# Issue order of the first weight chunk's low-part split and the first prompt tile's normalisation on VectorE

A Trainium2 kernel in Tile, reviewed for correctness before it was run.

## The reference

~~~python
import math
import jax, jax.numpy as jnp
from jax import lax
import numpy as np
D_MODEL = 1024
BATCH = 1
SEQ = 1024
DEPTH = 1
DEC_BATCH = 1
DEC_SEQ = 32
PAST_LEN = 128
CHUNK = 64
Q_BLOCK = 128
N_MEM = 256
EPS = 1e-6
DA_HEADS = 4
DA_HEAD_DIM = D_MODEL // 16
DA_VDIM = 2 * DA_HEAD_DIM
DA_QK = DA_HEADS * 2 * DA_HEAD_DIM
DA_WIDTH = DA_HEADS * DA_VDIM
ROPE_THETA = 500000.0
ROT_DIM = DA_HEAD_DIM // 4
LRU_WIDTH = D_MODEL // 4
LRU_BLOCKS = 4
LRU_BLOCK = LRU_WIDTH // LRU_BLOCKS
CONV_W = 4
LRU_C = 8.0
MX_HEADS = 4
MX_HEAD_DIM = D_MODEL // 16
MX_WIDTH = MX_HEADS * MX_HEAD_DIM
MIX_WIDTH = DA_WIDTH + LRU_WIDTH + MX_WIDTH
IN_SIZES = (DA_QK, DA_QK, DA_WIDTH, DA_WIDTH, LRU_WIDTH, LRU_WIDTH, MX_WIDTH, MX_WIDTH)
IN_WIDTH = 2 * DA_QK + 2 * DA_WIDTH + 2 * LRU_WIDTH + 2 * MX_WIDTH
kernel_name = "hybrid_diffattn_rglru_memxattn_stream_step"
def rms_norm(x, g):
    xf = x.astype(jnp.float32)
    y = xf * lax.rsqrt(jnp.mean(xf * xf, axis=-1, keepdims=True) + EPS)
    return (y * g.astype(jnp.float32)).astype(x.dtype)
def rope(x, pos):
    half = ROT_DIM // 2
    inv = ROPE_THETA ** (-jnp.arange(0, ROT_DIM, 2, dtype=jnp.float32) / ROT_DIM)
    ang = pos.astype(jnp.float32)[:, None] * inv[None, :]
    shape = (1, pos.shape[0]) + (1,) * (x.ndim - 3) + (half,)
    cos = jnp.cos(ang).reshape(shape)
    sin = jnp.sin(ang).reshape(shape)
    xr = x[..., :ROT_DIM].astype(jnp.float32)
    x1, x2 = xr[..., :half], xr[..., half:]
    rot = jnp.concatenate([x1 * cos - x2 * sin, x2 * cos + x1 * sin], axis=-1).astype(x.dtype)
    return jnp.concatenate([rot, x[..., ROT_DIM:]], axis=-1)
def split_cols(t, sizes):
    idx, acc = [], 0
    for s in sizes[:-1]:
        acc += s
        idx.append(acc)
    return jnp.split(t, idx, axis=-1)
def diff_attend(q, k, v, q_pos, k_pos, lam):
    s = jnp.einsum('bqhcd,bkhcd->bhcqk', q, k).astype(jnp.float32) * (DA_HEAD_DIM ** -0.5)
    mask = (k_pos[None, :] // CHUNK) <= (q_pos[:, None] // CHUNK)
    s = jnp.where(mask[None, None, None], s, jnp.float32(-1e30))
    p = jax.nn.softmax(s, axis=-1)
    w = p[:, :, 0] - lam * p[:, :, 1]
    return jnp.einsum('bhqk,bkhe->bqhe', w.astype(v.dtype), v)
def lru_branch(xb, conv_buf, h0, conv_w, conv_b, w_a, b_a, w_x, b_x, lru_lambda):
    B, T, W = xb.shape
    xp = jnp.concatenate([conv_buf.astype(xb.dtype), xb], axis=1)
    xc = conv_b
    for j in range(CONV_W):
        xc = xc + xp[:, j:j + T] * conv_w[j]
    new_buf = xp[:, -(CONV_W - 1):]
    xbk = xc.reshape(B, T, LRU_BLOCKS, LRU_BLOCK)
    r = jax.nn.sigmoid(jnp.einsum('btni,nij->btnj', xbk, w_a).reshape(B, T, W) + b_a)
    i = jax.nn.sigmoid(jnp.einsum('btni,nij->btnj', xbk, w_x).reshape(B, T, W) + b_x)
    log_a = -LRU_C * r.astype(jnp.float32) * jax.nn.softplus(-lru_lambda.astype(jnp.float32))
    a = jnp.exp(log_a)
    b = jnp.sqrt(-jnp.expm1(2.0 * log_a)) * (i * xc).astype(jnp.float32)
    def combine(e, l):
        return (e[0] * l[0], l[0] * e[1] + l[1])
    a_cum, h = lax.associative_scan(combine, (a, b), axis=1)
    h = h + a_cum * h0.astype(jnp.float32)[:, None, :]
    return h.astype(xb.dtype), new_buf, h[:, -1].astype(xb.dtype)
def mem_kv(mem, mem_norm_g, w_mem_kv, mx_k_norm_g):
    B, N, _ = mem.shape
    kv = rms_norm(mem, mem_norm_g) @ w_mem_kv
    k, v = split_cols(kv, (MX_WIDTH, MX_WIDTH))
    k = rms_norm(k.reshape(B, N, MX_HEADS, MX_HEAD_DIM), mx_k_norm_g)
    return k, v.reshape(B, N, MX_HEADS, MX_HEAD_DIM)
def layer(x, q_pos, past_k, past_v, conv_buf, h0, m_k, m_v, p, lambda_init, blocked):
    B, T, _ = x.shape
    hn = rms_norm(x, p['norm_g'])
    proj = hn @ p['w_in']
    dq, dk, dv, dg, lx, lg, mq, mg = split_cols(proj, IN_SIZES)
    q = rope(rms_norm(dq.reshape(B, T, DA_HEADS, 2, DA_HEAD_DIM), p['da_q_norm_g']), q_pos)
    k_new = rope(rms_norm(dk.reshape(B, T, DA_HEADS, 2, DA_HEAD_DIM), p['da_k_norm_g']), q_pos)
    v_new = dv.reshape(B, T, DA_HEADS, DA_VDIM)
    if past_k is None:
        k_all, v_all, k_pos = k_new, v_new, q_pos
    else:
        k_all = jnp.concatenate([past_k.astype(k_new.dtype), k_new], axis=1)
        v_all = jnp.concatenate([past_v.astype(v_new.dtype), v_new], axis=1)
        k_pos = jnp.arange(past_k.shape[1] + T, dtype=jnp.int32)
    f32 = jnp.float32
    lam = (jnp.exp(jnp.sum(p['lambda_q1'].astype(f32) * p['lambda_k1'].astype(f32)))
           - jnp.exp(jnp.sum(p['lambda_q2'].astype(f32) * p['lambda_k2'].astype(f32))) + lambda_init)
    if blocked:
        nb = T // Q_BLOCK
        qb = q.reshape(B, nb, Q_BLOCK, DA_HEADS, 2, DA_HEAD_DIM).transpose(1, 0, 2, 3, 4, 5)
        pb = q_pos.reshape(nb, Q_BLOCK)
        ob = lax.map(lambda a: diff_attend(a[0], k_all, v_all, a[1], k_pos, lam), (qb, pb))
        o = ob.transpose(1, 0, 2, 3, 4).reshape(B, T, DA_HEADS, DA_VDIM)
    else:
        o = diff_attend(q, k_all, v_all, q_pos, k_pos, lam)
    o = rms_norm(o, p['da_subln_g']) * (1.0 - lambda_init)
    out_a = o.reshape(B, T, DA_WIDTH) * jax.nn.silu(dg)
    hl, new_buf, h_last = lru_branch(lx, conv_buf, h0, p['lru_conv_w'], p['lru_conv_b'], p['lru_w_a'],
                                     p['lru_b_a'], p['lru_w_x'], p['lru_b_x'], p['lru_lambda'])
    out_b = hl * jax.nn.silu(lg)
    qm = rms_norm(mq.reshape(B, T, MX_HEADS, MX_HEAD_DIM), p['mx_q_norm_g'])
    sm = jnp.einsum('bqhd,bkhd->bhqk', qm, m_k.astype(qm.dtype)).astype(f32) * (MX_HEAD_DIM ** -0.5)
    pm = jax.nn.softmax(sm, axis=-1)
    om = jnp.einsum('bhqk,bkhd->bqhd', pm.astype(qm.dtype), m_v.astype(qm.dtype)).reshape(B, T, MX_WIDTH)
    out_c = om * jax.nn.silu(mg)
    y = x + jnp.concatenate([out_a, out_b, out_c], axis=-1) @ p['w_out']
    return y, k_new, v_new, new_buf, h_last
def setup_inputs(seed: int = 0) -> dict:
    key = jax.random.key(seed)
    ks = jax.random.split(key, 40)
    n = lambda i, shape, s=1.0: jax.random.normal(ks[i], shape, jnp.float32) * s
    a8 = jax.random.uniform(ks[39], (DEPTH, LRU_WIDTH), jnp.float32, 0.9, 0.999)
    a0 = a8 ** (1.0 / LRU_C)
    return {
        'x_prompt': n(0, (BATCH, SEQ, D_MODEL)),
        'x_sample': n(1, (DEC_BATCH, DEC_SEQ, D_MODEL)),
        'mem_prompt': n(2, (BATCH, N_MEM, D_MODEL)),
        'cache_diff_k': n(3, (DEPTH, DEC_BATCH, PAST_LEN, DA_HEADS, 2, DA_HEAD_DIM)),
        'cache_diff_v': n(4, (DEPTH, DEC_BATCH, PAST_LEN, DA_HEADS, DA_VDIM)),
        'cache_mem_k': n(5, (DEPTH, DEC_BATCH, N_MEM, MX_HEADS, MX_HEAD_DIM)),
        'cache_mem_v': n(6, (DEPTH, DEC_BATCH, N_MEM, MX_HEADS, MX_HEAD_DIM)),
        'state_lru_conv': n(7, (DEPTH, DEC_BATCH, CONV_W - 1, LRU_WIDTH)),
        'state_lru_h': n(8, (DEPTH, DEC_BATCH, LRU_WIDTH)),
        'norm_g': 1.0 + n(9, (DEPTH, D_MODEL), 0.02),
        'w_in': n(10, (DEPTH, D_MODEL, IN_WIDTH), D_MODEL ** -0.5),
        'da_q_norm_g': 1.0 + n(11, (DEPTH, DA_HEAD_DIM), 0.02),
        'da_k_norm_g': 1.0 + n(12, (DEPTH, DA_HEAD_DIM), 0.02),
        'lambda_q1': n(13, (DEPTH, DA_HEAD_DIM), 0.1),
        'lambda_k1': n(14, (DEPTH, DA_HEAD_DIM), 0.1),
        'lambda_q2': n(15, (DEPTH, DA_HEAD_DIM), 0.1),
        'lambda_k2': n(16, (DEPTH, DA_HEAD_DIM), 0.1),
        'da_subln_g': 1.0 + n(17, (DEPTH, DA_VDIM), 0.02),
        'lru_conv_w': n(18, (DEPTH, CONV_W, LRU_WIDTH), CONV_W ** -0.5),
        'lru_conv_b': n(19, (DEPTH, LRU_WIDTH), 0.01),
        'lru_w_a': n(20, (DEPTH, LRU_BLOCKS, LRU_BLOCK, LRU_BLOCK), LRU_BLOCK ** -0.5),
        'lru_b_a': n(21, (DEPTH, LRU_WIDTH), 0.01),
        'lru_w_x': n(22, (DEPTH, LRU_BLOCKS, LRU_BLOCK, LRU_BLOCK), LRU_BLOCK ** -0.5),
        'lru_b_x': n(23, (DEPTH, LRU_WIDTH), 0.01),
        'lru_lambda': jnp.log(a0) - jnp.log1p(-a0),
        'mem_norm_g': 1.0 + n(24, (DEPTH, D_MODEL), 0.02),
        'w_mem_kv': n(25, (DEPTH, D_MODEL, 2 * MX_WIDTH), D_MODEL ** -0.5),
        'mx_q_norm_g': 1.0 + n(26, (DEPTH, MX_HEAD_DIM), 0.02),
        'mx_k_norm_g': 1.0 + n(27, (DEPTH, MX_HEAD_DIM), 0.02),
        'w_out': n(28, (DEPTH, MIX_WIDTH, D_MODEL), MIX_WIDTH ** -0.5),
    }
def reference(x_prompt, x_sample, mem_prompt, cache_diff_k, cache_diff_v, cache_mem_k, cache_mem_v,
              state_lru_conv, state_lru_h, norm_g, w_in, da_q_norm_g, da_k_norm_g, lambda_q1, lambda_k1,
              lambda_q2, lambda_k2, da_subln_g, lru_conv_w, lru_conv_b, lru_w_a, lru_b_a, lru_w_x, lru_b_x,
              lru_lambda, mem_norm_g, w_mem_kv, mx_q_norm_g, mx_k_norm_g, w_out):
    Bp, Tp, _ = x_prompt.shape
    Bs, Ts, _ = x_sample.shape
    pos_p = jnp.arange(Tp, dtype=jnp.int32)
    pos_s = cache_diff_k.shape[2] + jnp.arange(Ts, dtype=jnp.int32)
    yp, ys = x_prompt, x_sample
    kp_l, vp_l, mkp_l, mvp_l, cp_l, hp_l = [], [], [], [], [], []
    ks_l, vs_l, cs_l, hs_l = [], [], [], []
    for l in range(DEPTH):
        p = dict(norm_g=norm_g[l], w_in=w_in[l], da_q_norm_g=da_q_norm_g[l], da_k_norm_g=da_k_norm_g[l],
                 lambda_q1=lambda_q1[l], lambda_k1=lambda_k1[l], lambda_q2=lambda_q2[l], lambda_k2=lambda_k2[l],
                 da_subln_g=da_subln_g[l], lru_conv_w=lru_conv_w[l], lru_conv_b=lru_conv_b[l],
                 lru_w_a=lru_w_a[l], lru_b_a=lru_b_a[l], lru_w_x=lru_w_x[l], lru_b_x=lru_b_x[l],
                 lru_lambda=lru_lambda[l], mx_q_norm_g=mx_q_norm_g[l], w_out=w_out[l])
        lambda_init = 0.8 - 0.6 * math.exp(-0.3 * l)
        mk_p, mv_p = mem_kv(mem_prompt, mem_norm_g[l], w_mem_kv[l], mx_k_norm_g[l])
        zbuf = jnp.zeros((Bp, CONV_W - 1, LRU_WIDTH), yp.dtype)
        zh = jnp.zeros((Bp, LRU_WIDTH), yp.dtype)
        yp, k_p, v_p, c_p, h_p = layer(yp, pos_p, None, None, zbuf, zh, mk_p, mv_p, p, lambda_init,
                                       Tp > Q_BLOCK and Tp % Q_BLOCK == 0)
        ys, k_s, v_s, c_s, h_s = layer(ys, pos_s, cache_diff_k[l], cache_diff_v[l], state_lru_conv[l],
                                       state_lru_h[l], cache_mem_k[l], cache_mem_v[l], p, lambda_init, False)
        kp_l.append(k_p); vp_l.append(v_p); mkp_l.append(mk_p); mvp_l.append(mv_p)
        cp_l.append(c_p); hp_l.append(h_p)
        ks_l.append(k_s); vs_l.append(v_s); cs_l.append(c_s); hs_l.append(h_s)
    return (yp, ys,
            jnp.stack(kp_l), jnp.stack(vp_l), jnp.stack(mkp_l), jnp.stack(mvp_l),
            jnp.stack(cp_l), jnp.stack(hp_l),
            jnp.stack(ks_l), jnp.stack(vs_l), jnp.stack(cs_l), jnp.stack(hs_l))
_first_inputs = setup_inputs
def setup_inputs(seed=0):
    import zlib
    import numpy as np
    out = dict(_first_inputs(seed))
    spreads = {}
    factors = {'norm_g': 2.772,
     'da_q_norm_g': 8.0,
     'da_k_norm_g': 3.118,
     'lambda_q1': 3.257,
     'lambda_k1': 4.928,
     'lambda_q2': 3.209,
     'lambda_k2': 4.438,
     'da_subln_g': 22.693,
     'lru_b_a': 35.099,
     'lru_b_x': 24.344,
     'mem_norm_g': 2.844,
     'mx_q_norm_g': 22.256,
     'mx_k_norm_g': 2.726,
     'lru_conv_b': 2.765}
    for name, (base, spread) in spreads.items():
        noise = np.random.default_rng([zlib.crc32(name.encode()), seed]).standard_normal(out[name].shape)
        drawn = base * np.exp(spread * noise) if base else spread * noise
        out[name] = __import__('jax').numpy.asarray(drawn.astype(out[name].dtype))
    for name, factor in factors.items():
        out[name] = (out[name] * factor).astype(out[name].dtype)
    return out
_narrow_inputs = setup_inputs
def setup_inputs(seed=0):
    out = dict(_narrow_inputs(seed))
    wider = {'da_subln_g': 3.14, 'mem_norm_g': 3.2, 'mx_q_norm_g': 5.19, 'mx_k_norm_g': 3.07}
    for name, times in wider.items():
        mean = out[name].mean()
        out[name] = (mean + times * (out[name] - mean)).astype(out[name].dtype)
    return out
_drawn_inputs = setup_inputs
def setup_inputs(seed=0):
    import zlib
    import numpy as np
    out = dict(_drawn_inputs(seed))
    spreads = {}
    factors = {}
    for name, (base, spread) in spreads.items():
        noise = np.random.default_rng([zlib.crc32(name.encode()), seed]).standard_normal(out[name].shape)
        drawn = base * np.exp(spread * noise) if base else spread * noise
        out[name] = __import__('jax').numpy.asarray(drawn.astype(out[name].dtype))
    for name, factor in factors.items():
        out[name] = (out[name] * factor).astype(out[name].dtype)
    return out
~~~

## The kernel before

This version passed the check below.

Parts that the change does not touch are left out, as marked.

~~~python
from contextlib import ExitStack
import concourse.bass as bass
import concourse.tile as tile
from concourse import mybir
from concourse.masks import make_identity
F32 = mybir.dt.float32
F32R = mybir.dt.float32r
AF = mybir.ActivationFunctionType
ALU = mybir.AluOpType
AX = mybir.AxisListType
PSUM = bass.MemoryType.PSUM
DRAM = bass.MemoryType.DRAM
P = 128
T = 1024
NS = 32
TT = T + NS
D = 1024
KT = D // P
NT = T // P
EPS = 1e-6
LAMBDA_INIT = 0.2
NEG = -1e30
E_CONST = 2.718281828459045
_ROWS = (("norm_g", 8), ("mem_norm_g", 8), ("lru_conv_w", 8), ("lru_conv_b", 2), ("lru_b_a", 2), ("lru_b_x", 2),
         ("lru_lambda", 2), ("state_lru_h", 2), ("state_lru_conv", 6), ("da_subln_g", 1))
NR = sum(c for _, c in _ROWS)
_BCAST = ("da_q_norm_g", "da_k_norm_g", "mx_q_norm_g", "mx_k_norm_g", "lambda_q1", "lambda_k1", "lambda_q2",
          "lambda_k2")
ORDER = "h0 lx lg h1 dg0 mk mq h2 h3 dg1".split()
PR = {"att": 6, "consts": 37, "evac": 11, "fetch": 1, "fetch0": 11, "gate": 53, "kq": 27, "lru": 13, "lrus": 58, "lrux": 48, "memc": 33, "meme": 47, "memo": 19, "memp": 48, "mempt": 55, "mems": 3, "mixT": 53, "mixd": 22, "normT": 16, "normT0": 34, "out": 16, "outin": 34, "silu": 18, "split": 56, "split0": 56}
TUNE = {"LAG": 0, "O": 3, "PENALTY": 1283, "S": 6, "acc": 3, "aging": 12, "lanes": 3, "tr": 4, "wACT": 455, "wDVE": 94, "wPE": 11, "wPOOL": 54, "F": 1.07, "M": 200, "twice": 127, "LAG2": 3, "mg0": 0, "mg1": 0, "mg2": 1, "mg3": 2, "mg4": 3}
LEAST = {"acc": 2, "tr": 1, "S": 2, "O": 1}
PE, ACT, DVE, POOL, SP = "PE", "ACT", "DVE", "POOL", "SP"
GET, WAIT, PRIO = "GET", "WAIT", "PRIO"
# ... lines 35 to 60 left out
class Use:
# ... lines 62 to 65 left out
    def rel(self, d, t):
        self.banks.free.append((d, t))
        self.banks.used[self.name] -= 1
class Ring:
    def __init__(self, size):
        self.size, self.pos, self.live = size, 0, []
    def take(self, n):
# ... lines 73 to 76 left out
        for o, e, d in self.live:
            hit = o < end and pos < e or skipped and o < skipped[1] and skipped[0] < e
            if hit:
                if d.d is None:
                    return None
                if d.d.t > t.t:
                    t = d.d
        self.live = [x for x in self.live if not (x[0] < end and pos < x[1])]
        ev = Event()
        self.live.append((pos, end, ev))
        self.pos = end
        return pos, t, ev
class Sched:
    HOP = {(PE, ACT): 200.0, (PE, DVE): 200.0, (DVE, ACT): 130.0, (DVE, POOL): 160.0, (DVE, PE): 230.0,
           (ACT, DVE): 152.0, (ACT, PE): 242.0, (ACT, POOL): 206.0, (POOL, DVE): 60.0, (POOL, PE): 150.0,
           (POOL, ACT): 110.0, (DVE, DVE): 57.0, (POOL, POOL): 102.0, (ACT, ACT): 150.0}
    WINDOW = {PE: TUNE["wPE"], ACT: TUNE["wACT"], DVE: TUNE["wDVE"], POOL: TUNE["wPOOL"], SP: 0.0}
# ... lines 94 to 99 left out
    def spawn(self, gen, prio):
        p = [prio, self.n, gen, None]
        self.n += 1
        self.procs.append(p)
        self._step(p, None)
    def _step(self, p, value):
        try:
            p[3] = p[2].send(value)
            while p[3][0] is PRIO:
                p[0] = p[3][1]
                p[3] = p[2].send(None)
# ... lines 111 to 113 left out
    def _settle(self):
        moved = True
        while moved:
            moved = False
            for p in sorted(self.procs, key=lambda p: (p[0], p[1])):
                r = p[3]
                if r is None:
                    continue
                if r[0] is WAIT and r[1].d is not None:
                    self._step(p, r[1].d)
                    moved = True
                elif r[0] is GET:
                    if not isinstance(r[1], Slots):
                        got = r[1].take(*r[2:])
                        if got is not None:
                            self._step(p, got)
                            moved = True
                    else:
                        n = r[2] if len(r) > 2 else 1
                        if len(r[1].free) >= n:
                            r[1].free.sort(key=lambda d: d.t)
                            got, r[1].free[:] = r[1].free[n - 1], r[1].free[n:]
                            self._step(p, got)
                            moved = True
    def _start(self, op):
        e = op[0]
        t = self.eng[e]
        for d in op[2]:
            t = max(t, d.t + self.HOP.get((d.e, e), 0.0) + (TUNE["M"] if e is PE and d.e is not PE else 0.0))
        return t
    def _ready(self, op):
        return max([0.0] + [d.t + self.HOP.get((d.e, op[0]), 0.0) for d in op[2]])
    def run(self):
        while self.procs:
            self._settle()
            best = {}
            for p in self.procs:
                if p[3][0] in (GET, WAIT):
                    continue
                t = self._start(p[3])
                best.setdefault(p[3][0], []).append((t, p[0], p[1], p))
            if not best:
                if not self.procs:
                    return
                raise RuntimeError("the processes wait for each other: " + str([p[2].__name__ for p in self.procs]))
            if ACT in best:
                best[ACT] = [(t + (TUNE["PENALTY"] if len(p[3]) > 4 and self.table not in p[3][4] else 0.0), a, b, p)
                             for t, a, b, p in best[ACT]]
            e = min(best, key=lambda e: min(best[e])[0])
            lim = min(best[e])[0] + self.WINDOW[e]
            k = TUNE["aging"]
            t, _, _, p = min((c for c in best[e] if c[0] <= lim),
                             key=lambda c: (c[1] if e is PE or not k else self._ready(c[3][3]) + c[1] * k, c[2]))
            op = p[3]
            cost = op[1] * (1.0 if e is PE else TUNE["F"])
            if len(op) > 4 and self.table not in op[4]:
                self.table = op[4][0]
                cost += 1283.0
# ... lines 172 to 177 left out
def c_act(n, ap=0, acc=False, sb=False):
    return (90.0 if sb else 51.0) + 0.833 * n + 93.0 * ap + (93.0 if acc else 0.0)
def c_dve(n, ap=0, fast=False):
    return 68.0 + (0.52 if fast else 1.042) * n + 60.0 * ap
def c_pool(n):
# ... lines 183 to 187 left out
def emit(tc, A, Y):
    nc = tc.nc
    V_, S_, G_, T_, Q_ = nc.vector, nc.scalar, nc.gpsimd, nc.tensor, nc.sync
    class Pool:
        def __init__(self, name, bufs=1, **kw):
            self.side = kw.get("side")
            self.es = ExitStack()
            self.p = self.es.enter_context(tc.tile_pool(name=name, bufs=bufs, **kw))
        def t(self, shape, name, dt=F32, bufs=None, tag=None):
            kw = {} if bufs is None else {"bufs": bufs}
            return self.p.tile(shape, dt, name=name, tag=tag or name, **kw)
        def close(self):
# ... lines 200 to 214 left out
    LO, HI = slice(0, 64), slice(64, P)
# ... lines 216 to 237 left out
    R = {}
# ... lines 239 to 243 left out
    XH = xT.t([P, KT, TT], "XH", F32R)
    XL = xT.t([P, KT, TT], "XL", F32R)
    XS = xT.t([P, KT, 2 * NS], "XS", F32R)
    wp = Pool("wp", side="left")
    WCOLS = 4480
    WH = wp.t([P, WCOLS], "WH", F32R)
    WL = wp.t([P, WCOLS], "WL", F32R)
# ... lines 251 to 256 left out
    def columns():
        d = yield from dma(rows, A["rows"], kb=22)
        g, (bank,) = yield GET, tr_s
        d = yield PE, c_pe(NR), [d, g], lambda: T_.transpose(bank[:, :NR], rows, ident[:NR, :NR])
        d = yield DVE, c_dve(NR), [d], lambda: V_.tensor_copy(pcol, bank[:, :NR])
        tr_s.rel(d, bank)
        pcol_ev.set(d)
# ... lines 264 to 279 left out
    def small_consts():
        yield WAIT, pcol_ev
        lmb = pcol[:, R["lru_lambda"]:R["lru_lambda"] + 2]
        def ts(out, in0, s1, s2, o0, o1=None):
            kw = {} if o1 is None else {"op1": o1}
            return lambda: G_.tensor_scalar(out=out, in0=in0, scalar1=s1, scalar2=s2, op0=o0, **kw)
        def tt(out, in0, in1, o):
            return lambda: G_.tensor_tensor(out=out, in0=in0, in1=in1, op=o)
        d = yield from dma(bc_in.rearrange("p i d -> p (i d)"), A["bcast"].to_broadcast([P, 512]), kb=256)
        d = yield from dma(rope_t, A["rope"], kb=144)
        for i in (1, 3):
            d = yield POOL, c_pool(64), [d], ts(bc_in[:, i, :], bc_in[:, i, :], 8.0, None, ALU.mult)
        consts_ev.set(d)
        d = yield POOL, c_pool(64), [d], tt(lamp[:, 0, :], bc_in[:, 4, :], bc_in[:, 5, :], ALU.mult)
        d = yield POOL, c_pool(64), [d], tt(lamp[:, 1, :], bc_in[:, 6, :], bc_in[:, 7, :], ALU.mult)
        d = yield DVE, c_dve(128), [d], lambda: V_.tensor_reduce(out=lam2, in_=lamp, axis=AX.X, op=ALU.add)
        d = yield POOL, c_pow(2), [d], tt(lam2, econst.to_broadcast([P, 2]), lam2, ALU.pow)
        d = yield POOL, c_pool(1), [d], tt(neglam, lam2[:, 1:2], lam2[:, 0:1], ALU.subtract)
        d = yield POOL, c_pool(1), [d], ts(neglam, neglam, LAMBDA_INIT, None, ALU.subtract)
        d = yield POOL, c_pool(1), [d], ts(spm, lmb, -1.0, 0.0, ALU.mult, ALU.max)
        d = yield POOL, c_pool(1), [d], ts(spx, lmb, 0.0, None, ALU.max)
        d = yield POOL, c_pool(1), [d], tt(spe, spm, spx, ALU.add)
        d = yield POOL, c_pool(1), [d], ts(spe, spe, -1.0, None, ALU.mult)
        d = yield POOL, c_pow(2), [d], tt(spe, econst.to_broadcast([P, 2]), spe, ALU.pow)
        d = yield POOL, c_pool(1), [d], ts(sps, spe, 2.0, None, ALU.add)
        d = yield DVE, 75.0, [d], lambda: V_.reciprocal(out=sps, in_=sps)
        d = yield POOL, c_pool(1), [d], tt(sps, sps, spe, ALU.mult)
        d = yield POOL, c_pool(1), [d], tt(spx, sps, sps, ALU.mult)
        d = yield POOL, c_pool(1), [d], ts(sp4, spx, 1.0 / 17, 1.0 / 15, ALU.mult, ALU.add)
        for m in (13, 11, 9, 7, 5, 3, 1):
            d = yield POOL, c_pool(1), [d], tt(sp4, sp4, spx, ALU.mult)
            d = yield POOL, c_pool(1), [d], ts(sp4, sp4, 1.0 / m, None, ALU.add)
        d = yield POOL, c_pool(1), [d], tt(sp4, sp4, sps, ALU.mult)
        d = yield POOL, c_pool(1), [d], ts(sp4, sp4, 2.0, None, ALU.mult)
        d = yield POOL, c_pool(1), [d], tt(sp4, sp4, spm, ALU.add)
        d = yield POOL, c_pool(1), [d], ts(sp4, sp4, 4.0, None, ALU.mult)
        d = yield POOL, c_pool(1), [d], ts(sm8, sp4, -2.0, None, ALU.mult)
        d = yield POOL, c_pool(1), [d], ts(gs, pc("da_subln_g"), (1.0 - LAMBDA_INIT) * P ** 0.5, None, ALU.mult)
        yield POOL, c_pool(1), [d], lambda: G_.memset(half, 0.5)
    ev = Pool("ev", side="left")
    xst = Pool("xst", side="left")
    rows = xst.t([NR, P], "rows")
    sq = ev.t([P, 4, 65], "sq")
    if tc:
        G_.memset(sq[:, :, 64:], 64 * EPS)
    nat_s, sq_s, slo_s, on_s = Slots(4), Slots(1), Slots(1), Slots(5)
    behind = {1: [], 2: []}
    def split(h, l, src, n, deps, eng_l=DVE, then=()):
        def high():
            S_.activation(out=h, in_=src, func=AF.Copy)
            while then:
                then.pop()()
        d = yield ACT, c_act(n), deps, high
        e, c = (V_, c_dve(n)) if eng_l == DVE else (G_, c_pool(n))
        d2 = yield eng_l, c, [d], lambda: e.tensor_tensor(out=l, in0=src, in1=h.bitcast(F32), op=ALU.subtract)
        return d2
    def split_v(vn, h, l, n, deps):
        d = yield DVE, c_dve(n, fast=True), deps, lambda: V_.tensor_copy(h, vn)
        d = yield POOL, c_pool(n), [d], lambda: G_.tensor_tensor(out=l, in0=vn, in1=h.bitcast(F32), op=ALU.subtract)
        return d
    def rsqrt(rs, ss, n, k, deps):
        d = yield POOL, c_pow(k), deps, lambda: G_.tensor_tensor(
            out=rs[:n], in0=ss[:n], in1=mhalf[:n].to_broadcast([n, k]), op=ALU.pow)
        return d
    def rsqrt_mean(rs, ss, n, k, cnt, deps):
        d = yield POOL, c_pool(k), deps, lambda: G_.tensor_scalar(
            out=rs[:n], in0=ss[:n], scalar1=1.0 / cnt, scalar2=EPS, op0=ALU.mult, op1=ALU.add)
        d = yield from rsqrt(rs, rs, n, k, [d])
        return d
    def gain_qk(n):
        return bc_in[:n, 0:2, :].rearrange("p a (o d) -> p a o d", o=1).to_broadcast([n, 2, 2, 64])
    rs_s = {}
    def head_norm(src, n, c, gain, dst, deps, sb=False, free=None, between=None):
        w = c * 64
        s3 = src.rearrange("p (c d) -> p c d", c=c)
        d3 = dst.rearrange("p (c d) -> p c d", c=c)
        slot = rs_s.setdefault(c, Slots(2))
        g0 = yield GET, sq_s
        d = yield ACT, c_act(w, sb=sb), deps + [g0], lambda: S_.activation(out=sq[:n, :c, :64], in_=s3, func=AF.Square)
        db = (yield between) if between else None
        g1 = yield GET, slot
        ss = ev.t([P, c], f"ss{c}", bufs=2)
        rs = ev.t([P, c], f"rs{c}", bufs=2)
        d = yield DVE, c_dve(w), [d, g1], lambda: V_.tensor_reduce(out=ss[:n], in_=sq[:n, :c], axis=AX.X, op=ALU.add)
        sq_s.rel(d)
        d = yield from rsqrt(rs, ss, n, c, [d])
        ds = yield DVE, c_dve(w), [d], lambda: V_.tensor_tensor(
            out=d3, in0=s3, in1=bcast(rs[:n], [n, c, 64], 2), op=ALU.mult)
        slot.rel(ds)
        if free:
# ... lines 370 to 375 left out
    def rope(dst, i, n, c, deps):
# ... lines 377 to 381 left out
        d = yield POOL, c_pool(32 * c), deps + [g], lambda: G_.tensor_tensor(out=t[:n], in0=x, in1=cs, op=ALU.mult)
        for o, a, b, op in ((0, 0, 8, ALU.subtract), (8, 8, 0, ALU.add)):
            d = yield POOL, c_pool(8 * c), [d], lambda: G_.tensor_tensor(
                out=d3[:, :, o:o + 8], in0=t[:n, :, 0, a:a + 8], in1=t[:n, :, 1, b:b + 8], op=op)
        rt_s.rel(d)
        return d
    def stacks(k, q, deps):
# ... lines 389 to 401 left out
        for o, x, y, w in lo:
            d = yield DVE, c_dve(w) + 80.0, [h], lambda: V_.tensor_tensor(out=o, in0=x, in1=y.bitcast(F32), op=ALU.subtract)
            if twice:
                to, ti = twice.pop(0)
                w = q[5]
                pool = sc.eng[POOL] + c_pool(w) < sc.eng[ACT] + c_act(w, sb=True) + TUNE["twice"]
                if pool:
                    e = yield POOL, 0.75 * c_pool(w), [h], lambda: G_.tensor_copy(to, ti)
                else:
                    e = yield ACT, c_act(w, sb=True) + 50.0, [h], lambda: S_.activation(out=to, in_=ti, func=AF.Copy)
                ready.append(e)
        return d, ready + [d]
    class Chunk:
        def __init__(self, n, srcs, scale):
            self.n, self.srcs, self.scale = n, srcs, scale
            self.ready = [Event() for _ in range(KT)]
            self.off = [None] * KT
            self.gone = [Event() for _ in range(KT)]
            self.got = [Event() for _ in range(KT)]
            self.raw = [None] * KT
            self.buf, self.ring = [WH, WL], w_ring
            self.ks = list(range(KT))
        def h(self, k, c0, n):
            return self.buf[0][:, self.off[k] + c0:self.off[k] + c0 + n]
        def l(self, k, c0, n):
            return self.buf[1][:, self.off[k] + c0:self.off[k] + c0 + n]
    def fetch_all(chs):
        for ch in chs:
            for k in ch.ks:
                if ch is chs[0]:
                    yield PRIO, 1 + 2 * (k // 4)
                    g, raw = Done(), xst.t([P, 384], f"wraw{k}")
                else:
                    g = yield GET, raw_s
                    raw = wp.t([P, 384], "wraw", bufs=3)
                o = 0
                for src in ch.srcs:
                    s = src[k * P:(k + 1) * P]
                    w = src.shape[1] if len(src.shape) == 2 else src.shape[1] * src.shape[2]
                    d = raw[:, o:o + w]
                    d = d if len(src.shape) == 2 else d.rearrange("p (c d) -> p c d", c=src.shape[1])
                    dd = yield from dma(d, s, [g], kb=w / 2)
                    o += w
                ch.raw[k] = raw
                ch.got[k].set(dd)
            yield PRIO, PR["fetch"]
    def split_all(chs):
        dp = yield WAIT, pcol_ev
        for ch in chs:
            n, scale = ch.n, ch.scale
            for k in ch.ks:
                dd = yield WAIT, ch.got[k]
                du = Done()
                if ch.ring is not w_ring:
                    du = yield WAIT, mix_up
                raw = ch.raw[k]
                ch.off[k], g, ch.gone[k] = yield GET, ch.ring, n
                h, l = ch.h(k, 0, n), ch.l(k, 0, n)
                def high():
                    S_.activation(out=h, in_=raw[:, :n], func=AF.Copy, scale=scale(k))
                    while ch is chs[0] and behind[2]:
                        behind[2].pop()()
                d = yield ACT, c_act(n, 1, sb=True), [dd, g, dp, du], high
                d = yield DVE, c_dve(n, 1), [d], lambda: V_.scalar_tensor_tensor(
                    out=l, in0=raw[:, :n], scalar=scale(k), in1=h.bitcast(F32), op0=ALU.mult, op1=ALU.subtract)
                if ch is not chs[0]:
                    raw_s.rel(d)
                ch.ready[k].set(d)
            yield PRIO, PR["split"]
    def norm_g(k):
        return pc("norm_g", k)
    XT0, XT = [Event() for _ in range(NT + 1)], [Event() for _ in range(NT + 1)]
    def mm3(out, ah, al, bh, bl, first, last, n, deps):
        yield PE, c_pe(n), deps, lambda: T_.matmul(out, ah, bh, start=first, stop=False)
        yield PE, c_pe(n), deps, lambda: T_.matmul(out, ah, bl, start=False, stop=False)
        d = yield PE, c_pe(n), deps, lambda: T_.matmul(out, al, bh, start=False, stop=last)
        return d
    def unit_nat(ch, i, c0, n, last, x_ev=None):
        e0, e1 = x_ev or (XT0, XT)
        xd = yield WAIT, e0[i]
        g, (acc,) = yield GET, acc_s
        k0, k9 = ch.ks[0], ch.ks[-1]
        for k in ch.ks:
            if k == ch.ks[4]:
                xd = yield WAIT, e1[i]
            wd = yield WAIT, ch.ready[k]
            if i < NT:
                ts = slice(i * P, (i + 1) * P)
                d = yield from mm3(acc[:, :n], XH[:, k, ts], XL[:, k, ts], ch.h(k, c0, n), ch.l(k, c0, n),
                                   k == k0, k == k9, n, [g, xd, wd])
            else:
                for j, w in enumerate((ch.h(k, c0, n), ch.l(k, c0, n))):
                    d = yield PE, c_pe(n, 64), [g, xd, wd], lambda: T_.matmul(
                        acc[:2 * NS, :n], XS[:, k, :], w, start=(k == k0 and j == 0), stop=(k == k9 and j == 1))
            if last:
                ch.gone[k].set(d)
        return acc, d
    def fold_s(acc, n, d):
        g = yield GET, slo_s
        o = ev.t([NS, 384], "s_sum")
        e = yield ACT, c_act(n), [d, g], lambda: S_.activation(out=o[:, :n], in_=acc[NS:2 * NS, :n], func=AF.Copy)
        e = yield DVE, c_dve(n), [e], lambda: V_.tensor_tensor(out=o[:, :n], in0=acc[:NS, :n], in1=o[:, :n], op=ALU.add)
        acc_s.rel(e, acc)
        return o, e
    def unit_T(ch, c0, grp, last):
        for e in XT:
            yield WAIT, e
        g, (acc,) = yield GET, acc_s
        ts = slice(grp * 352, grp * 352 + 352)
        for k in range(KT):
            wd = yield WAIT, ch.ready[k]
            d = yield from mm3(acc[:, :352], ch.h(k, c0, P), ch.l(k, c0, P), XH[:, k, ts], XL[:, k, ts],
                               k == 0, k == KT - 1, 352, [g, wd])
            if last:
                ch.gone[k].set(d)
        return acc, d
    xt_s, xss_s = Slots(4), Slots(4)
    def norm_T(src, n, dst_h, dst_l, done, extra=None, prio=None, first=None):
        g = yield GET, xt_s
        xt = xst.t([P, D], "xt", bufs=4)
        sq = dst_h if extra is None else xst.t([P, KT, P], "xjunk")
        if n < P:
            g = yield from clear(xt, D, [g])
        yield from norm_T_in(xt, sq, src, n, dst_h, dst_l, done, [g], extra, xt_s, prio, first)
    def norm_T_in(xt, sq, src, n, dst_h, dst_l, done, after=(), extra=None, slots=None, prio=None, first=None):
        d = yield from dma(xt[:n], src, list(after), kb=512)
        if prio is not None:
            yield PRIO, prio
        g2 = yield GET, xss_s
        ss = ev.t([P, 1], "ss", bufs=4)
        rs = ev.t([P, 1], "rs", bufs=4)
        def squares():
            S_.activation(out=sq[:n], in_=xt[:n].rearrange("p (k t) -> p k t", k=KT), func=AF.Square, accum_out=ss[:n])
        todo = behind.get(XT0.index(first)) if first else None
        d = yield ACT, c_act(D, 0, True), [d, g2], squares if todo is None else lambda: todo.append(squares)
        d = yield from rsqrt_mean(rs, ss, n, 1, D, [d])
        d = yield DVE, c_dve(D, 1, True), [d], lambda: V_.tensor_scalar(
            out=xt[:n], in0=xt[:n], scalar1=rs[:n], scalar2=None, op0=ALU.mult)
        xss_s.rel(d)
        for hf in range(2):
            g, (bank,) = yield GET, tr_s
            tr = bank.rearrange("p (k t) -> p k t", k=4)
            for k in range(4):
                kk = hf * 4 + k
                dt_ = yield PE, c_pe(128), [d, g], lambda: T_.transpose(
                    tr[:, k, :], xt[:, kk * P:(kk + 1) * P], ident)
            h, l = dst_h[:, hf * 4:hf * 4 + 4, :], dst_l[:, hf * 4:hf * 4 + 4, :]
            e = yield from split(h, l, tr[:, :, :n], 4 * n, [dt_], then=behind[1] if first is XT0[0] else ())
            tr_s.rel(e, bank)
            if extra is not None:
                e = yield DVE, c_dve(4 * NS), [e], lambda: V_.tensor_copy(extra[:, hf * 4:hf * 4 + 4, 0:NS], h.bitcast(F32))
                e = yield DVE, c_dve(4 * NS), [e], lambda: V_.tensor_copy(extra[:, hf * 4:hf * 4 + 4, NS:2 * NS],
                                                                         l.bitcast(F32))
            if first and hf == 0:
                first.set(e)
        if slots:
            xt_s.rel(dt_)
        done.set(e)
    low_q = {}
    def zero_halves(p, after=()):
        for key, n in ((p.side, T), (p.side + "s", NS)):
            ql = low_q[key] = p.t([P, 2, n], "QL" + key, F32R)
            yield POOL, c_pool(n) / 2, list(after), lambda: G_.memset(ql[HI, 0, :].bitcast(F32), 0.0)
            yield POOL, c_pool(n) / 2, list(after), lambda: G_.memset(ql[LO, 1, :].bitcast(F32), 0.0)
    class Head:
        def __init__(self, h, d):
            self.h, self.d = h, d
            p = kvB if h == 3 else kvA
            kv = p.t([P, 2, 2 * T], "KV", F32R)
            self.K = kv[:, 0].rearrange("p (c t) -> p c t", c=2)
            self.V = kv[:, 1].rearrange("p (b s e) -> p b s e", b=NT, s=2)
            self.QA = p.t([P, 2, T], "QA", F32R)
            self.QL = low_q[p.side]
            self.Ks = p.t([P, 2, P + NS], "Ks", F32R)
            self.Vs = p.t([P, 2, 2, P], "Vs", F32R)
            self.QAs = p.t([P, 2, NS], "QAs", F32R)
            self.QLs = low_q[p.side + "s"]
# ... lines 579 to 583 left out
    def head_evac(o, i, acc, d0):
# ... lines 585 to 598 left out
        d = yield from rope(nat[:n, :256], i, n, 4, [d])
        yk, yv = (Y["kp"], Y["vp"]) if i < NT else (Y["ks"], Y["vs"])
        ts = slice(i * P, i * P + n) if i < NT else slice(0, NS)
        o.nat_d[i] = d
# ... lines 603 to 653 left out
    def attention(o, i):
        n, h = rows_of(i), o.h
        if i < NT:
# ... lines 657 to 661 left out
            QA, QL = o.QA[:, :, i * P:(i + 1) * P], o.QL[:, :, i * P:(i + 1) * P]
# ... lines 663 to 674 left out
        for c in range(2):
            gP = yield GET, P_s[c]
            Pc.append(wk.t([P, 1024], f"P{c}", bufs=2 - c))
            if i == NT and c == 0:
                gP = yield from clear(Pc[0][:, :2 * P], 256, [gP])
            St, sd = [], []
            g, Sb = yield GET, S_s, ns
            for s, (k0, ln) in enumerate(segs):
                S = Sb[s][:, :ln]
                St.append(S)
                ks = slice(k0, k0 + ln)
                yield PE, c_pe(ln), [g, kd], lambda: T_.matmul(S[:n], QA[:, c], K[:, c, ks], start=True, stop=False)
                d = yield PE, c_pe(ln), [g, kd], lambda: T_.matmul(S[:n], QL[:, c], K[:, c, ks], start=False, stop=True)
                sd.append(d)
            for s, (k0, ln) in enumerate(segs):
                S, d = St[s], sd[s]
                if i < NT and s == ns - 1:
                    d = yield DVE, 74.0, [d], lambda: V_.memset(S[0:64, ln - 64:ln], NEG)
                d = yield DVE, c_dve(ln), [d, gm], lambda: V_.tensor_reduce(
                    out=mx[:n, c, s:s + 1], in_=S[:n], axis=AX.X, op=ALU.max, negate=True)
            if ns == 2:
                d = yield DVE, 70.0, [d], lambda: V_.tensor_tensor(
                    out=mx[:n, c, 0:1], in0=mx[:n, c, 0:1], in1=mx[:n, c, 1:2], op=ALU.min)
            for s, (k0, ln) in enumerate(segs):
                e = yield ACT, c_act(ln, 1, True), [d, gP], lambda: S_.activation(
                    out=Pc[c][:n, k0:k0 + ln], in_=St[s][:n], func=AF.Exp, bias=mx[:n, c, 0:1],
                    accum_out=sm[:n, c, s:s + 1]), ("exp",)
# ... lines 702 to 707 left out
        OP = wk.t([P, P + 1], "OP", bufs=4)
# ... lines 709 to 711 left out
        d = yield DVE, 187.0, [d], lambda: V_.scalar_tensor_tensor(
            out=cf[:n], in0=cf[:n], scalar=neglam[:n], in1=sm[:n, 0, 0:1], op0=ALU.mult, op1=ALU.mult)
        d = yield DVE, c_dve(nk, 1) + 57.0, [d], lambda: V_.scalar_tensor_tensor(
            out=Pc[0][:n, :nk], in0=Pc[1][:n, :nk], scalar=cf[:n], in1=Pc[0][:n, :nk], op0=ALU.mult, op1=ALU.add)
        P_s[1].rel(d)
        nb = len(blocks)
        O = None
        for b0 in range(0, nb, 4):
# ... lines 720 to 730 left out
            if O is None:
                gO, (Ob,) = yield GET, O_s
                O = Ob[:, :256].rearrange("p (s e) -> p s e", s=2)
            for b in bs:
                for u in (uh, ul):
                    t = yield PE, c_pe(256, n), [e, gO, vd], lambda: T_.matmul(
                        O[:n].rearrange("p s e -> p (s e)"), u[:, b - b0, :n],
                        V[:, b].rearrange("p s e -> p (s e)"),
                        start=(b == 0 and u is uh), stop=(b == nb - 1 and u is ul))
            u_s.rel(t)
        P_s[0].rel(t)
        d = yield DVE, c_dve(256), [t, gq], lambda: V_.tensor_reduce(
            out=OP[:n, :P], in_=O[:n].rearrange("p s e -> p e s"), axis=AX.X, op=ALU.add)
        O_s.rel(d, Ob)
# ... lines 745 to 753 left out
    def att_lane(items):
        while items:
            h, i = items.pop(0)
            yield WAIT, head_up[h]
            yield from attention(heads[h], i)
    def head_w(h):
        return [A["w_in"].rearrange("k (g c) -> k g c", c=512)[:, 0:3, h * P:(h + 1) * P]]
    L = 1060
# ... lines 762 to 778 left out
    def lru_pad(ft):
        XP = XPs[ft] = lru.t([P, L + 3], f"XP{ft}")
# ... lines 781 to 784 left out
    def lru_evac_x(ft, grp, acc, d):
        XP = XPs[ft]
# ... lines 787 to 797 left out
    def silu2(row, grp, acc, d):
        g = yield GET, nat_s
        w = 352
        t = ev.t([P, 512], "nat", bufs=4)
        d = yield ACT, c_act(w), [d, g], lambda: S_.activation(out=t[:, :w], in_=acc[:, :w], func=AF.Tanh, scale=0.5), ("exp", "sig")
        d = yield DVE, c_dve(w), [d], lambda: V_.scalar_tensor_tensor(out=t[:, :w], in0=t[:, :w], scalar=1.0,
                                                                      in1=acc[:, :w], op0=ALU.add, op1=ALU.mult)
        acc_s.rel(d, acc)
# ... lines 806 to 809 left out
    def lru_tails(d):
# ... lines 811 to 813 left out
        t4 = ev.t([P, 512], "nat", bufs=4)
        d = yield DVE, c_dve(P), [d, g], lambda: V_.tensor_copy(t4[:16, :P], tr[:16, :P])
        tr_s.rel(d, tr)
        for nm, r0, n in (("conv_p", 0, 6), ("conv_s", 6, 6), ("h_p", 12, 2), ("h_s", 14, 2)):
# ... lines 818 to 821 left out
    def lru_chain(ft, dx):
        XP = XPs[ft]
# ... lines 824 to 829 left out
        XC = lru.t([P, L], "XC", tag="XC")
        d = yield DVE, c_dve(L, 1, True), [dx, d0], lambda: V_.tensor_scalar(
            out=XC, in0=XP[:, 0:L], scalar1=pc("lru_conv_w", ft), scalar2=pc("lru_conv_b", ft), op0=ALU.mult, op1=ALU.add)
        for j in range(1, 4):
            d = yield DVE, c_dve(L), [d], lambda: V_.scalar_tensor_tensor(
                out=XC, in0=XP[:, j:j + L], scalar=pc("lru_conv_w", 2 * j + ft), in1=XC, op0=ALU.mult, op1=ALU.add)
        if ft == 1:
# ... lines 837 to 842 left out
        RG = lru.t([P, L], "RG")
        IG = lru.t([P, L], "IG", tag=ti)
        for g, dst, bn in ((0, RG, "lru_b_a"), (1, IG, "lru_b_x")):
            for c0, cn in ((0, 354), (354, 354), (708, 352)):
                ga, (acc,) = yield GET, acc_s
                cs = slice(c0, c0 + cn)
                d = yield from mm3(acc[:, :cn], wb["h"][:, g, ft], wb["l"][:, g, ft], XCh[:, cs], XCl[:, cs], True, True,
                                   cn, [ga, dc, wbd])
                e = yield ACT, c_act(cn, 1), [d] + rg_free[1:] * g, lambda: S_.activation(out=dst[:, cs], in_=acc[:, :cn], func=AF.Sigmoid,
                                                                       bias=pc(bn, ft)), ("sig",)
                acc_s.rel(e, acc)
        W2 = lru.t([P, L], "W2", tag="XCl")
        w = yield ACT, c_act(L, 1), [e], lambda: S_.activation(out=W2, in_=RG, func=AF.Exp, scale=sm8[:, ft:ft + 1]), ("exp",)
        d = yield ACT, c_act(L, 1), [e], lambda: S_.activation(out=RG, in_=RG, func=AF.Tanh, scale=sp4[:, ft:ft + 1]), ("exp", "sig")
        d = yield ACT, c_act(L), [d], lambda: S_.activation(out=RG, in_=RG, func=AF.Sqrt), ("sqrt",)
        e = yield POOL, c_pool(L), [e], lambda: G_.tensor_tensor(out=IG, in0=IG, in1=XC, op=ALU.mult)
        if ft == 0:
            xc_free.set(e)
        e = yield DVE, c_dve(L), [e, w], lambda: V_.scalar_tensor_tensor(out=IG, in0=W2, scalar=1.0, in1=IG,
                                                                         op0=ALU.add, op1=ALU.mult)
        d = yield POOL, c_pool(L), [d, e], lambda: G_.tensor_tensor(out=IG, in0=IG, in1=RG, op=ALU.mult)
        H = lru.t([P, L], "H", tag=th)
# ... lines 865 to 871 left out
        if ft == 1:
            sc.spawn(lru_tails(dt), PR["lru"])
        rg_free.append(d)
        yield from dma(bt_d[:, ft, :T], H[:, :T], [d], kb=512)
        d = yield from dma(bt_d[:, ft, T:], H[:, ss_], [d], kb=16)
        rg_free.append(d)
        lru_done[ft].set(d)
    NM = 256
# ... lines 880 to 899 left out
    MK = MV = MX = PT = mw = QAm = QLm = None
    def mem_start():
# ... lines 902 to 909 left out
        MK = kv[:, :1024].rearrange("p (c g t) -> p c g t", c=2, g=2)
        MV = kv[:, 1024:].rearrange("p (k h s e) -> p k h s e", k=2, h=4, s=2)
        big = mem.t([P, 4096], "PT", F32R)
        MX = big.rearrange("p (b s k t) -> p b s k t", b=2, s=2, k=KT)
        PT = big.rearrange("p (s k h t) -> p s k h t", s=2, k=2, h=4)
# ... lines 915 to 962 left out
    def mix_T(i):
        n, t0 = rows_of(i), i * P
        ds = []
        for e in lru_done + [bt_ev[i]] + [gt_ev[r, c] for r in range(4) for c in range(3)] + [mix_up]:
            x = yield WAIT, e
            ds.append(x)
        xd = yield WAIT, xfree[i]
        g = yield GET, bt_s
# ... lines 971 to 983 left out
    def mix_diff(i):
        n, t0 = rows_of(i), i * P
        d = yield WAIT, mix_up
        gd = [d]
        for e in [gt_ev[4 + r, c] for r in range(4) for c in range(3) if t0 < 352 * c + 352 and 352 * c < t0 + n]:
            x = yield WAIT, e
            gd.append(x)
        od = [d]
        for e in o_ready[i]:
            x = yield WAIT, e
            od.append(x)
        xd = yield WAIT, xfree[i]
        g = yield GET, mn_s
# ... lines 997 to 1007 left out
        for h in range(4):
            d = yield ACT, c_act(129, 0, True, True), [dl, g], lambda: S_.activation(
                out=msq[:n, h], in_=mn[:n, h], func=AF.Square, accum_out=mss[:n, h:h + 1])
        msq_s.rel(d)
# ... lines 1012 to 1016 left out
        for h in range(4):
            t = yield PE, c_pe(128), [d, g], lambda: T_.transpose(tr[:, h, :], mn[:, h, :P], ident)
        d = yield DVE, c_dve(4 * n, 1), [t, gd], lambda: V_.scalar_tensor_tensor(
            out=gt[:, :, :n], in0=tr[:, :, :n], scalar=gs, in1=gt[:, :, :n], op0=ALU.mult, op1=ALU.mult)
        tr_s.rel(d, bank)
# ... lines 1022 to 1025 left out
    def mem_probs(i, src, d, which, o_, gi, done):
# ... lines 1027 to 1042 left out
        for e in mem_ready[which, "k"]:
            x = yield WAIT, e
            dq.append(x)
        for c in range(2):
            gP = yield GET, Pm_s
# ... lines 1048 to 1053 left out
            S = Sb.rearrange("p (g k) -> p g k", g=2)
            for pr in range(2):
                yield PE, c_pe(256), dq + [g], lambda: T_.matmul(S[:n, pr, :], QAm[:, c, pr, :n], MK[:, c, pr, :],
                                                                 start=True, stop=False)
                d = yield PE, c_pe(256), dq + [g], lambda: T_.matmul(S[:n, pr, :], QLm[:, c, pr, :n], MK[:, c, pr, :],
                                                                     start=False, stop=True)
# ... lines 1060 to 1120 left out
    on_t, on_ev = {}, {}
    def out_in(todo):
        du = yield WAIT, mix_up
        for c, i in todo:
# ... lines 1125 to 1301 left out
_FLAT = {
# ... lines 1303 to 1306 left out
_OUTS = [
# ... lines 1308 to 1325 left out
def _build(arrays):
# ... lines 1327 to 1329 left out
    A, Y = {}, {}
    for name, a in arrays.items():
        A[name[3:]] = nc.dram_tensor(name, a.shape, mybir.dt.from_np(a.dtype), kind="ExternalInput").ap()
    for name, shape, _ in _OUTS:
        Y[name] = nc.dram_tensor(f"out_{name}", shape, F32, kind="ExternalOutput").ap()
# ... lines 1335 to 1352 left out
~~~

## The change

The change lets VectorE scale the first prompt tile before it computes the low half of the first weight block, since the scaling is on the path to the first transposes and matmuls. It adds a third list to `behind`, holds the emission of that one low-part instruction, and emits it directly after the tile's `tensor_scalar`. The model's costs and events stay as they were, so only the emitted order on VectorE moves. The lookup that defers the squares of tiles 1 and 2 is rewritten so that the new key does not catch tile 0.

~~~diff
--- before.py
+++ after.py
@@ -322,9 +322,9 @@
     sq = ev.t([P, 4, 65], "sq")
     if tc:
         G_.memset(sq[:, :, 64:], 64 * EPS)
     nat_s, sq_s, slo_s, on_s = Slots(4), Slots(1), Slots(1), Slots(5)
-    behind = {1: [], 2: []}
+    behind = {0: [], 1: [], 2: []}
     def split(h, l, src, n, deps, eng_l=DVE, then=()):
         def high():
             S_.activation(out=h, in_=src, func=AF.Copy)
             while then:
@@ -461,10 +461,12 @@
                     S_.activation(out=h, in_=raw[:, :n], func=AF.Copy, scale=scale(k))
                     while ch is chs[0] and behind[2]:
                         behind[2].pop()()
                 d = yield ACT, c_act(n, 1, sb=True), [dd, g, dp, du], high
-                d = yield DVE, c_dve(n, 1), [d], lambda: V_.scalar_tensor_tensor(
-                    out=l, in0=raw[:, :n], scalar=scale(k), in1=h.bitcast(F32), op0=ALU.mult, op1=ALU.subtract)
+                def low(l=l, raw=raw, h=h, k=k):
+                    V_.scalar_tensor_tensor(out=l, in0=raw[:, :n], scalar=scale(k), in1=h.bitcast(F32), op0=ALU.mult,
+                                            op1=ALU.subtract)
+                d = yield DVE, c_dve(n, 1), [d], (lambda: behind[0].append(low)) if ch is chs[0] and k == ch.ks[0] else low
                 if ch is not chs[0]:
                     raw_s.rel(d)
                 ch.ready[k].set(d)
             yield PRIO, PR["split"]
@@ -531,13 +533,16 @@
         ss = ev.t([P, 1], "ss", bufs=4)
         rs = ev.t([P, 1], "rs", bufs=4)
         def squares():
             S_.activation(out=sq[:n], in_=xt[:n].rearrange("p (k t) -> p k t", k=KT), func=AF.Square, accum_out=ss[:n])
-        todo = behind.get(XT0.index(first)) if first else None
+        todo = behind[XT0.index(first)] if first in XT0[1:3] else None
         d = yield ACT, c_act(D, 0, True), [d, g2], squares if todo is None else lambda: todo.append(squares)
         d = yield from rsqrt_mean(rs, ss, n, 1, D, [d])
-        d = yield DVE, c_dve(D, 1, True), [d], lambda: V_.tensor_scalar(
-            out=xt[:n], in0=xt[:n], scalar1=rs[:n], scalar2=None, op0=ALU.mult)
+        def scaled():
+            V_.tensor_scalar(out=xt[:n], in0=xt[:n], scalar1=rs[:n], scalar2=None, op0=ALU.mult)
+            while first is XT0[0] and behind[0]:
+                behind[0].pop()()
+        d = yield DVE, c_dve(D, 1, True), [d], scaled
         xss_s.rel(d)
         for hf in range(2):
             g, (bank,) = yield GET, tr_s
             tr = bank.rearrange("p (k t) -> p k t", k=4)
~~~

## The check

The check is the build for the chip, then a run in the instruction-level simulator with its race detector on. The run must end, and the outputs must be finite and agree with the reference within bounds. The ways it can end:

A. it passes
B. a data race: two accesses to the same memory (SBUF, PSUM or DRAM) that nothing orders, a PSUM bank conflict among them
C. a semaphore race: a wait that different increments can meet, or an increment or clear that is not ordered with a wait and can change what the wait sees
D. deadlock or hang: instructions wait on each other for ever, whether the build finds the cycle, the simulator stops, or the run times out
E. NaN or inf turns up in an output or on the way
F. wrong values: finite, but they differ from the reference by more than the check allows
G. a read of memory that was never written or still holds another tile's data, or an access out of bounds
H. the build refuses the kernel: no space, an operand or instruction that the hardware rules do not allow, or a check of the builder such as low-precision accumulation
I. the chip stops the program with an error

## The review, before the run

The scheduler's yields, costs and dependency lists are unchanged, so the modelled schedule should match the passing version's. What changes is the point in program order where one instruction is emitted. Tile derives its semaphores from that order. The questions are whether the held instruction is emitted at all, whether it is emitted before its readers, and with which operands.

**Held instruction against its readers.** `low` writes `l`, a region of `WL`. `ch.ready[k].set(d)` now fires before the write exists in program order, so `ready` alone no longer protects a reader.
- `unit_nat` first does `yield WAIT, e0[i]`. For tile 0 that is `XT0[0]`, set by `first.set(e)` after the `hf == 0` split, hence after `scaled` has been emitted and has drained the list.
- Tile 1's squares sit in `behind[1]` until tile 0's split, which follows `scaled`. The parent passes with this, so tile 1's later steps come after it too.
- Later tiles need their own DMA, squares, rsqrt, transposes and split before their `XT0` event. Overtaking tile 0's scaling is implausible.
- `unit_T` waits for every `XT`.

**Is it ever emitted?** This is the place that deserves the least trust. The only drain is `while first is XT0[0] and behind[0]` inside `scaled`, which runs once. If the model picked the low part after tile 0's scaling, `low` would be appended to a list that nobody empties. `WL` for `ks[0]` would then stay unwritten, and the simulator would report it when the first `mm3` reads it.
- The low part depends on one 192 KB weight block, `pcol` and one ACT copy of about 0.4 µs.
- The scaling depends on a 512 KB tile, a 1024-element Square of about 0.9 µs, a POOL multiply-add and a POOL pow.
- The first four weight blocks are fetched at priority 1.
- The low part therefore plausibly comes first. Restricting the hold to `k == ch.ks[0]` fits a schedule in which exactly that one instruction precedes the scaling. The omitted spawn code leaves this short of proof.

**Captured variables.** `low(l=l, raw=raw, h=h, k=k)` freezes the values that change per `k`. `n` and `scale` remain late-bound and would be rebound when `split_all` reaches its second chunk. Seven more blocks of the first chunk must be split before that, while the drain needs only tile 0's scaling. The wrapper `lambda: behind[0].append(low)` runs when the op is picked, before the generator rebinds `low`; the old lambdas relied on the same thing.

**Buffers held longer.** The first chunk's raw tile is `xst.t([P, 384], f"wraw{k}")`, one tag per `k`, so the later read holds no slot that another tile needs. `raw_s.rel(d)` is skipped for this chunk. The ring region in `WH`/`WL` is freed only through `ch.gone[k]`, set by the last matmul. `high` is emitted at its usual time, so `h` is written before `low` reads it.

**Deadlock.** The new order is topologically valid: `scaled` needs nothing that `low` produces, and `low` needs only DMA data, `pcol` and `h`. The generator still receives its event, so no process waits on the deferred callback.

**The lookup.** `behind.get(XT0.index(first))` would have returned the new list for tile 0 and stranded its squares. `first in XT0[1:3]` excludes index 0 and still maps 1 and 2 to their lists. `None` and the sample tile get `None`, as before.

**Operands and numerics.** The instruction, operands, dtypes and start partitions are the same, and so is the arithmetic. `xt`, `rs` and `n` in `scaled` belong to one generator instance. No PSUM access moves in a way that Tile does not track.

Chances: A 88%, B 1%, C 1%, D 2%, E 1%, F 1%, G 4%, H 2%, I 0%.

Forecast: A

## The result

The version passed the check.

## An earlier try

An earlier version of this change read memory that it had not written, or went out of bounds:

~~~text
RuntimeError: Attempt to read data for sbuf tensor WL_97 (id: 14) accessed memory that's uninitialized
~~~

From that version to this one:

~~~diff
--- before.py
+++ after.py
@@ -456,19 +456,19 @@
                     du = yield WAIT, mix_up
                 raw = ch.raw[k]
                 ch.off[k], g, ch.gone[k] = yield GET, ch.ring, n
                 h, l = ch.h(k, 0, n), ch.l(k, 0, n)
                 def high():
                     S_.activation(out=h, in_=raw[:, :n], func=AF.Copy, scale=scale(k))
                     while ch is chs[0] and behind[2]:
                         behind[2].pop()()
                 d = yield ACT, c_act(n, 1, sb=True), [dd, g, dp, du], high
-                def low():
+                def low(l=l, raw=raw, h=h, k=k):
                     V_.scalar_tensor_tensor(out=l, in0=raw[:, :n], scalar=scale(k), in1=h.bitcast(F32), op0=ALU.mult,
                                             op1=ALU.subtract)
                 d = yield DVE, c_dve(n, 1), [d], (lambda: behind[0].append(low)) if ch is chs[0] and k == ch.ks[0] else low
                 if ch is not chs[0]:
                     raw_s.rel(d)
                 ch.ready[k].set(d)
             yield PRIO, PR["split"]
     def norm_g(k):
         return pc("norm_g", k)
~~~

## Which parts matter

Each of these was run through the same check:

- the change without its part at lines 465 to 466 (from `d = yield DVE, c_dve(n, 1), [d], lambda: V_.scalar_tensor_tensor(`) of the kernel before: passed the check
- the change without its part at lines 535 to 539 (from `todo = behind.get(XT0.index(first)) if first else None`) of the kernel before: was refused by the build ("  line 1351, in kernel: nc = _build(arrays) /   line 1337, in _build: with tile.TileContext(nc) as tc:")

## Why

The change moves one emission. The callback for the first chunk's first low half no longer emits its instruction. It runs `behind[0].append(low)`, and `scaled` pops the list after tile 0's `V_.tensor_scalar`. Costs, dependency lists and events are untouched. Two things must hold: the held callback must name the right buffers when it finally runs, and it must run before any reader of that part of `WL` is emitted.

**What the callback names.** In `split_all` the names `l`, `raw`, `h` and `k` are rebound on every trip. The generator gets its event as soon as the append is done, so it moves on while the callback waits. `def low(l=l, raw=raw, h=h, k=k):` fixes the four values on the trip that makes the function.

The earlier try had `def low():` and no other difference. It stopped with "Attempt to read data for sbuf tensor WL_97 (id: 14) accessed memory that's uninitialized". Default arguments cannot alter the modelled schedule, so the callback was drained at the same place in both versions. In the earlier one it used a later trip's names, and the first block's low half was never written. The text does not say which later trip's values it took.

`n` and `scale` are still looked up late. They change only with the chunk, after the other first-chunk blocks have been handled, and the drain needs only tile 0's scaling. The pass agrees with this.

**Whether it is drained.** Inside `scaled`, `while first is XT0[0] and behind[0]:` is the only drain, and it runs once, with tile 0. Had the model picked the low half after that, the list would have kept the callback and `WL` would again have been unwritten. The passing run shows that the append came first under these costs and priorities. Nothing in the printed code enforces it. A retuned `PR` or `WINDOW` that reversed the two would bring the unwritten read back (not run).

**Readers.** `ch.ready[k].set(d)` now fires before the instruction exists in program order. For tile 0, `xd = yield WAIT, e0[i]` in `unit_nat` covers this. `scaled` is emitted first, then the transposes and the split, then `first.set(e)`, and only then can the tile's matmuls be emitted. `unit_T` waits for every event in `XT`. For the other tiles the order comes from `projections`, which runs `unit_nat` tile by tile, so their matmuls are emitted after those of tile 0.

**The lookup.** `behind` now has key 0, so the old `behind.get(XT0.index(first))` would return that list for tile 0. `if first in XT0[1:3]` keeps tile 0's `squares` immediate and leaves tiles 1 and 2 as they were.

The run without that part also lost the drain in `scaled`. Tile 0's `squares` and the low half would then both sit in a list that nobody empties. The build refused it inside `with tile.TileContext(nc) as tc:`. The final message is not printed, so what exactly was refused is not settled, and the run does not separate the lookup from the drain.

**Leaving the hold out.** Without the lines at 465 to 466 the kernel passes: `behind[0]` stays empty and the loop in `scaled` does nothing. The hold is therefore a choice of order and is not needed for correctness. No run above shows whether it saves time.

## On a chip

The pass covers the emitted order and the values. Whether moving the low half behind the scaling shortens the run on a chip is left open, since `HOP`, `WINDOW` and the cost functions are the kernel's own estimates and no timing is shown. The Trainium skill's "Trainium Architecture — The Big Picture" says that the engines synchronise only through semaphores. The held instruction takes `h` from ScalarE and its output goes to TensorE, so the new order relies on the generated waits on a chip; this rests on that page and on the code.

## The review in hindsight

The forecast was right. The step that decided it is "`low(l=l, raw=raw, h=h, k=k)` freezes the values that change per `k`", together with the note that `n` and `scale` stay late-bound and why that is harmless. The earlier try failed without exactly those defaults.

The place it trusted least, a drain that runs once, was well chosen. Its reason for expecting the low half first was an estimate from transfer sizes and op costs, which it called short of proof. The pass settles that point for this schedule.

One statement about the lookup is inaccurate. The review says the old lookup "would have returned the new list for tile 0 and stranded its squares". With `scaled` kept as it is after the change, the squares would not be stranded. They would be popped after the `tensor_scalar`, so they would be emitted after the multiply-add in `rsqrt_mean` had read `ss` and after `xt` had been overwritten. They are stranded only if the drain is missing too, as in the run with that part left out. The conclusion that the lookup had to change stands either way. The review's two ScalarE times are also a little low: before the factor `F`, `c_act` gives about 0.5 µs for a 384-wide copy and about 1.0 µs for the Square, which does not change the comparison.

## What to carry to other kernels

When an emission is held in a list and run later, check that the callback binds, when it is made, every loop variable that can be rebound before it runs; a late lookup here left one region of `WL` unwritten. Then find the drain and show that the append always comes before it and that every reader is emitted after it, because the completion event fires before the instruction exists. When a key is added to a table that other code looks up, go through each lookup for a caller that now matches.
